# A change to a kernel

A Trainium2 kernel in Tile for eight cores. Each change is traced through the code before it is run; then its result is given, and at the end why.

## The reference

~~~python
import math
import jax, jax.numpy as jnp
from jax import lax
import numpy as np
D_MODEL = 1024
BATCH = 1
SEQ = 512
DEPTH = 2
N_MIXERS = 2
SSM_GROUP = 16
SSM_GROUPS = D_MODEL // SSM_GROUP
SSM_STATE = 64
CONV_WIDTH = 3
FFN_HIDDEN = ((8 * D_MODEL + 3 * 256 - 1) // (3 * 256)) * 256
N_SSM_LAYERS = (DEPTH + 1) // 2
N_CONV_LAYERS = DEPTH // 2
RMS_EPS = 1e-6
DT_MIN = 1e-3
DT_MAX = 1e-1
kernel_name = "hybrid_s5_shortconv_adaln"
def rms_norm(x, g):
    x32 = x.astype(jnp.float32)
    y = x32 * lax.rsqrt(jnp.mean(x32 * x32, axis=-1, keepdims=True) + RMS_EPS)
    return (y * g.astype(jnp.float32)).astype(x.dtype)
def modulate(h, shift, scale):
    return h * (1.0 + scale) + shift
def _ssm_combine(e1, e2):
    a1r, a1i, b1r, b1i = e1
    a2r, a2i, b2r, b2i = e2
    ar = a2r * a1r - a2i * a1i
    ai = a2r * a1i + a2i * a1r
    br = a2r * b1r - a2i * b1i + b2r
    bi = a2r * b1i + a2i * b1r + b2i
    return (ar, ai, br, bi)
def s5_mixer(h, a_re, a_im, log_step, b_re, b_im, c_re, c_im, d, w_out):
    bsz, seqlen, _ = h.shape
    f32 = jnp.float32
    u = h.astype(f32).reshape(bsz, seqlen, SSM_GROUPS, SSM_GROUP)
    lr = jnp.minimum(a_re.astype(f32), -1e-4)
    li = a_im.astype(f32)
    dt = jnp.exp(log_step.astype(f32))[:, None]
    mag = jnp.exp(lr * dt)
    abr = mag * jnp.cos(li * dt)
    abi = mag * jnp.sin(li * dt)
    den = lr * lr + li * li
    qr = ((abr - 1.0) * lr + abi * li) / den
    qi = (abi * lr - (abr - 1.0) * li) / den
    br, bim = b_re.astype(f32), b_im.astype(f32)
    bbar_re = qr[..., None] * br - qi[..., None] * bim
    bbar_im = qr[..., None] * bim + qi[..., None] * br
    bu_re = jnp.einsum('blgh,gph->blgp', u, bbar_re)
    bu_im = jnp.einsum('blgh,gph->blgp', u, bbar_im)
    a_r = jnp.broadcast_to(abr[None, None], (1, seqlen, SSM_GROUPS, SSM_STATE))
    a_i = jnp.broadcast_to(abi[None, None], (1, seqlen, SSM_GROUPS, SSM_STATE))
    _, _, xr, xi = lax.associative_scan(_ssm_combine, (a_r, a_i, bu_re, bu_im), axis=1)
    y = (jnp.einsum('ghp,blgp->blgh', c_re.astype(f32), xr)
         - jnp.einsum('ghp,blgp->blgh', c_im.astype(f32), xi))
    y = y.reshape(bsz, seqlen, D_MODEL) + d.astype(f32) * h.astype(f32)
    y = jax.nn.gelu(y).astype(h.dtype)
    val, gate = jnp.split(y @ w_out, 2, axis=-1)
    return val * jax.nn.sigmoid(gate)
def short_conv_mixer(h, w_in, conv_w, w_out):
    bg, cg, v = jnp.split(h @ w_in, 3, axis=-1)
    cv = cg * v
    conv = lax.conv_general_dilated(
        cv, conv_w[:, None, :].astype(cv.dtype), window_strides=(1,),
        padding=[(CONV_WIDTH - 1, 0)], dimension_numbers=('NWC', 'WIO', 'NWC'),
        feature_group_count=D_MODEL)
    return (bg * conv) @ w_out
def swiglu(h, w_in, w_out):
    g, u = jnp.split(h @ w_in, 2, axis=-1)
    return (jax.nn.silu(g) * u) @ w_out
def setup_float32(seed: int = 0) -> dict:
    key = jax.random.key(0)
    ks = jax.random.split(key, 24)
    D, G, P, H, F = D_MODEL, SSM_GROUPS, SSM_STATE, SSM_GROUP, FFN_HIDDEN
    nrm = jax.random.normal
    x = nrm(ks[0], (BATCH, SEQ, D), jnp.float32)
    c = nrm(ks[1], (BATCH, D), jnp.float32)
    norm1_g = 1.0 + 0.02 * nrm(ks[2], (DEPTH, D), jnp.float32)
    norm2_g = 1.0 + 0.02 * nrm(ks[3], (DEPTH, D), jnp.float32)
    w_ada = 0.5 * D ** -0.5 * nrm(ks[4], (DEPTH, D, 6 * D), jnp.float32)
    b_ada = 0.01 * nrm(ks[5], (DEPTH, 6 * D), jnp.float32)
    n_idx = jnp.arange(P, dtype=jnp.float32)
    ssm_a_re = -0.5 + 0.01 * nrm(ks[6], (N_SSM_LAYERS, G, P), jnp.float32)
    ssm_a_im = math.pi * n_idx + 0.01 * nrm(ks[7], (N_SSM_LAYERS, G, P), jnp.float32)
    ssm_log_step = jax.random.uniform(ks[8], (N_SSM_LAYERS, G), jnp.float32,
                                      math.log(DT_MIN), math.log(DT_MAX))
    ssm_b_re = (2 * H) ** -0.5 * nrm(ks[9], (N_SSM_LAYERS, G, P, H), jnp.float32)
    ssm_b_im = (2 * H) ** -0.5 * nrm(ks[10], (N_SSM_LAYERS, G, P, H), jnp.float32)
    ssm_c_re = (2 * P) ** -0.5 * nrm(ks[11], (N_SSM_LAYERS, G, H, P), jnp.float32)
    ssm_c_im = (2 * P) ** -0.5 * nrm(ks[12], (N_SSM_LAYERS, G, H, P), jnp.float32)
    ssm_d = nrm(ks[13], (N_SSM_LAYERS, D), jnp.float32)
    ssm_w_out = D ** -0.5 * nrm(ks[14], (N_SSM_LAYERS, D, 2 * D), jnp.float32)
    conv_w_in = D ** -0.5 * nrm(ks[15], (N_CONV_LAYERS, D, 3 * D), jnp.float32)
    conv_w = CONV_WIDTH ** -0.5 * nrm(ks[16], (N_CONV_LAYERS, CONV_WIDTH, D), jnp.float32)
    conv_w_out = D ** -0.5 * nrm(ks[17], (N_CONV_LAYERS, D, D), jnp.float32)
    w_ffn_in = D ** -0.5 * nrm(ks[18], (DEPTH, D, 2 * F), jnp.float32)
    w_ffn_out = F ** -0.5 * nrm(ks[19], (DEPTH, F, D), jnp.float32)
    final_g = 1.0 + 0.02 * nrm(ks[20], (D,), jnp.float32)
    return {"x": x, "c": c, "norm1_g": norm1_g, "norm2_g": norm2_g,
            "w_ada": w_ada, "b_ada": b_ada,
            "ssm_a_re": ssm_a_re, "ssm_a_im": ssm_a_im, "ssm_log_step": ssm_log_step,
            "ssm_b_re": ssm_b_re, "ssm_b_im": ssm_b_im,
            "ssm_c_re": ssm_c_re, "ssm_c_im": ssm_c_im,
            "ssm_d": ssm_d, "ssm_w_out": ssm_w_out,
            "conv_w_in": conv_w_in, "conv_w": conv_w, "conv_w_out": conv_w_out,
            "w_ffn_in": w_ffn_in, "w_ffn_out": w_ffn_out, "final_g": final_g}
def reference_float32(x, c, norm1_g, norm2_g, w_ada, b_ada,
              ssm_a_re, ssm_a_im, ssm_log_step, ssm_b_re, ssm_b_im,
              ssm_c_re, ssm_c_im, ssm_d, ssm_w_out,
              conv_w_in, conv_w, conv_w_out,
              w_ffn_in, w_ffn_out, final_g):
    c_act = jax.nn.silu(c)
    for i in range(DEPTH):
        mods = c_act @ w_ada[i] + b_ada[i]
        sh1, sc1, g1, sh2, sc2, g2 = [m[:, None, :] for m in jnp.split(mods, 6, axis=-1)]
        h = modulate(rms_norm(x, norm1_g[i]), sh1, sc1)
        j = i // N_MIXERS
        if i % N_MIXERS == 0:
            mix = s5_mixer(h, ssm_a_re[j], ssm_a_im[j], ssm_log_step[j],
                           ssm_b_re[j], ssm_b_im[j], ssm_c_re[j], ssm_c_im[j],
                           ssm_d[j], ssm_w_out[j])
        else:
            mix = short_conv_mixer(h, conv_w_in[j], conv_w[j], conv_w_out[j])
        x = x + g1 * mix
        h = modulate(rms_norm(x, norm2_g[i]), sh2, sc2)
        x = x + g2 * swiglu(h, w_ffn_in[i], w_ffn_out[i])
    return rms_norm(x, final_g)
_drawn_inputs = setup_float32
def setup_float32(seed=0):
    import zlib
    import numpy as np
    out = dict(_drawn_inputs(seed))
    spreads = {}
    factors = {'norm1_g': 4.748,
     'norm2_g': 6.627,
     'b_ada': 3.072,
     'ssm_a_re': 64.0,
     'ssm_a_im': 51.432,
     'ssm_log_step': 58.864,
     'ssm_b_re': 64.0,
     'ssm_b_im': 64.0,
     'ssm_c_re': 64.0,
     'ssm_c_im': 64.0,
     'final_g': 8.783}
    for name, (base, spread) in spreads.items():
        noise = np.random.default_rng([zlib.crc32(name.encode()), seed]).standard_normal(out[name].shape)
        drawn = base * np.exp(spread * noise) if base else spread * noise
        out[name] = __import__('jax').numpy.asarray(drawn.astype(out[name].dtype))
    for name, factor in factors.items():
        out[name] = (out[name] * factor).astype(out[name].dtype)
    return out
def setup_inputs():
    return {k: jnp.asarray(v).astype(jnp.bfloat16) for k, v in setup_float32(0).items()}
def reference(**inputs):
    out = reference_float32(**{k: v.astype(jnp.float32) for k, v in inputs.items()})
    return jax.tree.map(lambda v: v.astype(jnp.bfloat16), out)
~~~

## The kernel

This version passes the check below. Parts that the changes do not touch are left out, as marked.

~~~python
from contextlib import ExitStack
import concourse.bass as bass
from concourse import mybir
F32 = mybir.dt.float32
BF16 = mybir.dt.bfloat16
AF = mybir.ActivationFunctionType
ALU = mybir.AluOpType
D = 1024
L = 512
H = 2
TH = L // H
FS = 352
FT = (128, 128, 96)
T = 8
NC = L // T
CH = NC // H
MAGIC = 12582912.0
TWO_PI = 6.283185307179586
C1 = 6.28125
C2 = 0.0019350051879882812
C3 = TWO_PI - C1 - C2
EPS = 1e-6
def input_shard_spec():
    c = ("core_a", "core_b", "hbm")
    return {
# ... lines 26 to 40 left out
def kernel(tc, ins, outs):
    nc = tc.nc
    out = outs[0]
    v, s, g, te, sy = nc.vector, nc.scalar, nc.gpsimd, nc.tensor, nc.sync
    pid = sy.partition_id()
# ... lines 46 to 52 left out
    ):
        ep_cm = tc.sbuf_pool(name="early", bufs=1)
        ep = ep_cm.__enter__()
        def psum(shape, dt=F32, name="ps"):
            return pp.tile(shape, dt, name=name, tag="ps")
        rowsA = cp.tile([33, 128], BF16, name="rowsA")
        rowsB = cp.tile([12, 128], BF16, name="rowsB")
        ls42 = cp.tile([4, 2], BF16, name="ls42")
        sy.dma_start(out=rowsA[0:8, :], in_=ins["c"].rearrange("o (k p) -> (o k) p", p=128))
        xt = ep.tile([128, 4, D], BF16, name="xt")
        xo = wp.tile([128, 4, 128], BF16, name="xo")
        xv = ins["x"][0].rearrange("(t p) d -> p t d", p=128)
        wada = wp.tile([128, 2, 6, 8, 128], BF16, name="wada")
        adav = ins["w_ada"].rearrange("l (k p) (m c) -> p l m k c", p=128, m=6)
        def load_ada(l, m):
            sy.dma_start(out=wada[:, l, m], in_=adav[:, l, m, :, bass.ds(own, 128)])
        for t in range(4):
            s.dma_start(out=xt[:, t], in_=xv[:, t])
        g.dma_start(out=ls42[:], in_=ins["ssm_log_step"][0].rearrange("(q e) -> q e", e=2))
        g.dma_start(out=rowsB[4:8, :], in_=ins["ssm_a_re"][0].rearrange("(q e) p -> q (e p)", e=2))
        g.dma_start(out=rowsB[8:12, :], in_=ins["ssm_a_im"][0].rearrange("(q e) p -> q (e p)", e=2))
        load_ada(0, 0)
        load_ada(0, 1)
        sy.dma_start(out=xo[:], in_=xv[:, :, bass.ds(own, 128)])
        sy.dma_start(
            out=rowsA[8:20, :],
            in_=ins["b_ada"].rearrange("l (m c) -> (l m) c", m=6)[:, bass.ds(own, 128)],
        )
        for i, (nm, n) in enumerate((("norm1_g", 2), ("norm2_g", 2))):
            g.dma_start(out=rowsA[20 + 2 * i : 22 + 2 * i, :], in_=ins[nm][:, :])
        g.dma_start(out=rowsA[24:25, :], in_=ins["ssm_d"][:, :])
        g.dma_start(out=rowsA[25:28, :], in_=ins["conv_w"][0])
        g.dma_start(out=rowsA[28:29, :], in_=ins["final_g"].rearrange("(o c) -> o c", o=1))
        Br = cp.tile([128, 4, 16], BF16, name="Br")
        Bi = cp.tile([128, 4, 16], BF16, name="Bi")
        Cin = ep.tile([128, 2, 2, 64], BF16, name="Cin")
        g.dma_start(out=Br[:], in_=ins["ssm_b_re"][0].rearrange("(q e) p h -> (e p) q h", e=2))
        g.dma_start(out=Bi[:], in_=ins["ssm_b_im"][0].rearrange("(q e) p h -> (e p) q h", e=2))
        for r, nm in enumerate(("ssm_c_re", "ssm_c_im")):
            cv_ = ins[nm][0].rearrange("g h p -> (g h) p")
            for e in range(2):
                g.dma_start(out=Cin[:, r, e, :], in_=cv_)
        for m in range(2, 6):
            load_ada(0, m)
        wglu = wp.tile([128, 8, 2, 128], BF16, name="wglu")
        gv = ins["ssm_w_out"][0].rearrange("(k p) (m c) -> p k m c", p=128, m=2)
        for m in range(2):
            sy.dma_start(out=wglu[:, :, m, :], in_=gv[:, :, m, bass.ds(own, 128)])
        wfi = [wp.tile([128, 8, 2, FS], BF16, name="wfi0"), None]
        wfo = [wp.tile([128, 8, 3, 128], BF16, name="wfo0"), None]
        wci = wp.tile([128, 8, 3, 128], BF16, name="wci")
        wco = wp.tile([128, 8, 128], BF16, name="wco")
        def load_ffn(l):
            fv = ins["w_ffn_in"][l].rearrange("(k p) (m c) -> p k m c", p=128, m=2)
            for m in range(2):
                sy.dma_start(out=wfi[l][:, :, m, :], in_=fv[:, :, m, bass.ds(pid * FS, FS)])
            for kt in range(3):
                r = FT[kt]
                ov = ins["w_ffn_out"][l].rearrange("(r f) c -> f r c", r=8)
                sy.dma_start(out=wfo[l][0:r, :, kt, :], in_=ov[kt * 128 : kt * 128 + r])
        load_ada(1, 0)
        load_ada(1, 1)
        load_ada(1, 3)
        load_ada(1, 4)
        load_ffn(0)
        cvv = ins["conv_w_in"][0].rearrange("(k p) (m c) -> p k m c", p=128, m=3)
        for m in range(3):
            sy.dma_start(out=wci[:, :, m, :], in_=cvv[:, :, m, bass.ds(own, 128)])
        load_ada(1, 2)
        sy.dma_start(out=wco[:], in_=ins["conv_w_out"][0].rearrange("(k p) c -> p k c", p=128))
        load_ada(1, 5)
        ident_f = cp.tile([128, 128], F32, name="ident_f")
        ident = cp.tile([128, 128], BF16, name="ident")
        ones_f = cp.tile([128, 128], F32, name="ones_f")
        ones_b = cp.tile([128, 1], BF16, name="ones_b")
        mhalf = cp.tile([128, 4], F32, name="mhalf")
        mult = cp.tile([128, 74], F32, name="mult")
        g.memset(ones_f[:], 1.0)
        g.memset(ones_b[:], 1.0)
        g.memset(mhalf[:], -0.5)
        g.affine_select(out=ident_f[:], in_=ones_f[:], pattern=[[1, 128]], compare_op=ALU.is_equal,
                        fill=0.0, base=0, channel_multiplier=-1)
        g.tensor_copy(out=ident[:], in_=ident_f[:])
        g.iota(mult[:, 0:9], pattern=[[1, 9]], base=0, channel_multiplier=0, allow_small_or_imprecise_dtypes=True)
        g.memset(mult[:, 9:10], 0.5)
        g.iota(mult[:, 10:74], pattern=[[8, 64]], base=0, channel_multiplier=0, allow_small_or_imprecise_dtypes=True)
        v.tensor_copy(out=rowsB[0:4, :].rearrange("q (e p) -> q e p", e=2),
                      in_=ls42[:].unsqueeze(2).to_broadcast([4, 2, 64]))
        psB = psum([128, 12], BF16)
        te.transpose(psB[:], rowsB[:], ident[0:12, 0:12])
        colB = cp.tile([128, 12], F32, name="colB")
        v.tensor_copy(out=colB[:], in_=psB[:])
        psA = psum([128, 29], BF16)
        te.transpose(psA[:, 0:8], rowsA[0:8, :], ident[0:8, 0:8])
        cact = cp.tile([128, 8], BF16, name="cact")
        dt = cp.tile([128, 4], F32, name="dt")
        s.activation(out=dt[:], in_=colB[:, 0:4], func=AF.Exp)
        s.activation(out=cact[:], in_=psA[:, 0:8], func=AF.Silu)
        psA2 = psum([128, 29], BF16)
        te.transpose(psA2[:], rowsA[0:29, :], ident[0:29, 0:29])
        colA = cp.tile([128, 29], F32, name="colA")
        v.tensor_copy(out=colA[:], in_=psA2[:])
        def t4(name):
            return cp.tile([128, 4], F32, name=name)
# ... lines 157 to 166 left out
        NM = 74
        ang = ep.tile([128, 2, 4, NM], F32, name="ang")
        rnd = ep.tile([128, 2, 4, NM], F32, name="rnd")
        trig = ep.tile([128, 2, 4, NM], F32, name="trig")
# ... lines 171 to 176 left out
        earg = cp.tile([128, 4, 9], F32, name="earg")
        v.tensor_tensor(out=earg[:], in0=mult[:, 0:9].unsqueeze(1).to_broadcast([128, 4, 9]),
                        in1=xx[:].unsqueeze(2).to_broadcast([128, 4, 9]), op=ALU.mult)
        mag = cp.tile([128, 4, 9], F32, name="mag")
# ... lines 181 to 184 left out
        A = cp.tile([128, 2, 4, 9], F32, name="A")
# ... lines 186 to 209 left out
        Bb = cp.tile([128, 2, 4, 16], F32, name="Bb")
        m1 = cp.tile([128, 4, 16], F32, name="m1")
        m2 = cp.tile([128, 4, 16], F32, name="m2")
# ... lines 213 to 218 left out
        BS = ep.tile([128, 2, 9, 4, 2, 16], BF16, name="BS")
        g.memset(BS[:].rearrange("p a b c d e -> p (a b c d e)"), 0.0)
        p1 = ep.tile([128, 8, 4, 16], F32, name="p1")
        p2 = ep.tile([128, 8, 4, 16], F32, name="p2")
        p3 = ep.tile([128, 8, 4, 16], F32, name="p3")
        p4 = ep.tile([128, 8, 4, 16], F32, name="p4")
        def bpow(a):
            return a[:, :, 0:8].rearrange("p q j -> p j q").unsqueeze(3).to_broadcast([128, 8, 4, 16])
        def bb(r):
            return Bb[:, r].unsqueeze(1).to_broadcast([128, 8, 4, 16])
        v.tensor_tensor(out=p1[:], in0=bb(0), in1=bpow(Are), op=ALU.mult)
# ... lines 230 to 236 left out
        BT = ep.tile([128, 2, 8, 128], BF16, name="BT")
# ... lines 238 to 243 left out
        CT = cp.tile([128, 2, 4, 16], F32, name="CT")
# ... lines 245 to 250 left out
        CC = ep.tile([128, 2, 9, 4, 2, 16], BF16, name="CC")
        g.memset(CC[:].rearrange("p a b c d e -> p (a b c d e)"), 0.0)
        def cpow(a):
            return a.rearrange("p q j -> p j q").unsqueeze(3).to_broadcast([128, 9, 4, 16])
        def cb(r):
            return CT[:, r].unsqueeze(1).to_broadcast([128, 9, 4, 16])
        c1, c2, c3, c4 = (ep.tile([128, 9, 4, 16], F32, name=f"cc{i}", tag=f"p{i + 1}") for i in range(4))
        nAre = cp.tile([128, 4, 9], F32, name="nAre")
# ... lines 259 to 267 left out
        KB = ep.tile([128, 8, 128], BF16, name="KB")
# ... lines 269 to 279 left out
        rho = ep.tile([128, 2, 4, NC], F32, name="rho")
# ... lines 281 to 285 left out
        mods = cp.tile([128, 12], F32, name="mods")
        def ada(l, m):
            i = l * 6 + m
            pm = psum([128, 1])
            for k in range(8):
                te.matmul(pm[:], lhsT=wada[:, l, m, k, :], rhs=cact[:, k : k + 1], start=(k == 0), stop=(k == 7))
            v.tensor_tensor(out=mods[:, i : i + 1], in0=pm[:], in1=colA[:, 8 + i : 9 + i], op=ALU.add)
        def mod(l, m):
            return mods[:, l * 6 + m : l * 6 + m + 1]
        def aff(dst, l, m, gcol):
            v.scalar_tensor_tensor(out=dst, in0=mod(l, m), scalar=1.0, in1=colA[:, gcol : gcol + 1],
                                   op0=ALU.add, op1=ALU.mult)
        ssq = cp.tile([128, 4], F32, name="ssq")
        junk = ep.tile([128, 2, D], BF16, name="junk")
# ... lines 300 to 307 left out
        a0 = cp.tile([128, 1], F32, name="a0")
        aff(a0[:], 0, 1, 20)
        rs0 = cp.tile([128, 4], F32, name="rs0")
        v.tensor_scalar(out=rs0[:], in0=ssq[:], scalar1=1.0 / D, scalar2=EPS, op0=ALU.mult, op1=ALU.add)
        g.tensor_tensor(out=rs0[:], in0=rs0[:], in1=mhalf[:], op=ALU.pow)
        xs = cp.tile([128, 4, 128], BF16, name="xs")
# ... lines 314 to 317 left out
        hT = ep.tile([128, T, NC], BF16, name="hT")
        v.tensor_scalar(out=hT[:], in0=px[:].rearrange("p a b -> p (a b)").rearrange("p (c t) -> p t c", t=T),
                        scalar1=a0[:], scalar2=mod(0, 0), op0=ALU.mult, op1=ALU.add)
        xr = [cp.tile([128, L], F32, name=f"xr{i}") for i in range(4)]
# ... lines 322 to 324 left out
        s.copy(out=xr[0][:], in_=px2[:].rearrange("p a b -> p (a b)"))
        FW = 128 + 2
        src, dst, names = {}, {}, []
        def xbuf(n, ss, ds_, dt, share=None, ssrc=None):
            names.append(n)
            src[n] = ssrc if ssrc is not None else xp.tile(ss, dt, name=f"s_{n}")
            dst[n] = dst[share] if share else xp.tile(ds_, dt, name=f"d_{n}")
        xbuf("md", [128, 3], [128, 8, 3], F32)
        for h in range(H):
# ... lines 334 to 340 left out
            xbuf(f"fin{h}", [128, FW], [128, 8, FW], F32)
        uniq = list({id(t): t for t in dst.values()}.values())
        with tc.collective(replica_groups=[list(range(8))], sems=len(names),
                           shared_outs=[t[:] for t in uniq]) as cc:
            sem = dict(zip(names, cc.sems))
            def send(n):
                inc = cc.remote_dma_broadcast_einops(dst[n][:], src[n][:], remote_sem=sem[n], repeat="R p f -> S p R f")
                cc.wait_inc(sem[n], inc, acquire=[dst[n][:]])
            Y = psum([128, T, NC])
            for j in range(T):
                te.matmul(Y[:, j:T, :], lhsT=KB[:, j, :], rhs=hT[:, 0 : T - j, :], start=(j == 0), stop=False,
                          skip_group_check=True)
            T1 = ep.tile([128, 2, 4, NC], F32, name="T1", tag="p1")
            T2 = ep.tile([128, 2, 4, NC], F32, name="T2", tag="p2")
            for q in range(4):
                qs = slice(32 * q, 32 * q + 32)
                Sq = psum([128, 2, NC])
                for r in range(2):
                    for t in range(T):
                        te.matmul(Sq[:, r, :], lhsT=BT[qs, r, T - 1 - t, :], rhs=hT[qs, t, :],
                                  start=(t == 0), stop=(t == T - 1))
                v.tensor_tensor(out=T1[:, :, q], in0=Sq[:], in1=cosT[:, q].unsqueeze(1).to_broadcast([128, 2, NC]), op=ALU.mult)
                v.tensor_tensor(out=T2[:, :, q], in0=Sq[:], in1=sinT[:, q].unsqueeze(1).to_broadcast([128, 2, NC]), op=ALU.mult)
            W = ep.tile([128, 2, 4, NC], F32, name="W", tag="p3")
            v.tensor_tensor(out=W[:, 0], in0=T1[:, 0], in1=T2[:, 1], op=ALU.add)
            v.tensor_tensor(out=W[:, 1], in0=T1[:, 1], in1=T2[:, 0], op=ALU.subtract)
            V = ep.tile([128, 2, 4, NC], F32, name="V", tag="p4")
            v.tensor_tensor_scan(out=V[:].rearrange("p a b c -> p (a b c)"), data0=rho[:].rearrange("p a b c -> p (a b c)"),
                                 data1=W[:].rearrange("p a b c -> p (a b c)"), initial=0.0, op0=ALU.mult, op1=ALU.add)
            U1 = ep.tile([128, 2, 4, NC], F32, name="U1", tag="p1")
            U2 = ep.tile([128, 2, 4, NC], F32, name="U2", tag="p2")
            v.tensor_tensor(out=U1[:], in0=V[:], in1=cosT.unsqueeze(1).to_broadcast([128, 2, 4, NC]), op=ALU.mult)
            g.tensor_tensor(out=U2[:], in0=V[:], in1=sinT.unsqueeze(1).to_broadcast([128, 2, 4, NC]), op=ALU.mult)
            X = ep.tile([128, 2, 4, NC + 1], BF16, name="X")
            g.memset(X[:, :, :, 0:1], 0.0)
            v.tensor_tensor(out=X[:, 0, :, 1:], in0=U1[:, 0], in1=U2[:, 1], op=ALU.subtract)
            v.tensor_tensor(out=X[:, 1, :, 1:], in0=U1[:, 1], in1=U2[:, 0], op=ALU.add)
            for h in range(H):
                for q in range(4):
                    qs = slice(32 * q, 32 * q + 32)
                    for t in range(T):
                        for r in range(2):
                            te.matmul(Y[qs, t, h * CH : (h + 1) * CH],
                                      lhsT=CC[:, r, t + 1, q].rearrange("p a b -> p (a b)"),
                                      rhs=X[:, r, q, h * CH : (h + 1) * CH], start=False,
                                      stop=True, skip_group_check=True)
            for h in range(H):
                s.activation(out=src[f"y{h}"][:].rearrange("p (c t) -> p t c", t=T), in_=Y[:, :, h * CH : (h + 1) * CH],
                             func=AF.Gelu_apprx_tanh)
                send(f"y{h}")
            ep_cm.__exit__(None, None, None)
            kp = stack.enter_context(tc.sbuf_pool(name="work", bufs=2, reuse_waits="tile"))
            wl = stack.enter_context(tc.sbuf_pool(name="late", bufs=1, reuse_waits="tile"))
            wfi[1] = wl.tile([128, 8, 2, FS], BF16, name="wfi1")
            wfo[1] = wl.tile([128, 8, 3, 128], BF16, name="wfo1")
            load_ffn(1)
            for m in range(2, 6):
                ada(0, m)
            for m in (0, 1, 3, 4, 2, 5):
                ada(1, m)
            norms = ((0, 4, 3, 22), (1, 1, 0, 21), (1, 4, 3, 23))
            for i, (l, ms, mb, gc) in enumerate(norms):
                v.tensor_copy(out=src["md"][:, i : i + 1], in_=mod(l, mb))
            send("md")
            g1h = cp.tile([128, 1], F32, name="g1h")
            v.tensor_scalar_mul(out=g1h[:], in0=mod(0, 2), scalar1=0.5)
            av = cp.tile([128, 3], F32, name="av")
            gav = cp.tile([128, 3], F32, name="gav")
# ... lines 409 to 412 left out
            xa_ = [cp.tile([128, L], F32, name=f"xa{i}") for i in range(2)]
            s.activation(out=xa_[0][:], in_=xr[0][:], func=AF.Copy, scale=av[:, 0:1])
            shb = cp.tile([128, 3, 8], BF16, name="shb")
            for i in range(3):
                v.tensor_copy(out=shb[:, i], in_=dst["md"][:, :, i])
            def bias_of(w, ni, cols, name):
                b = cp.tile([128, len(cols)], F32, name=name)
                pb = psum([128, len(cols)])
                v.memset(pb[:], 0.0)
                for i, (m, c0, cn) in enumerate(cols):
                    for k in range(8):
                        te.matmul(pb[0:cn, i : i + 1], lhsT=w[:, k, m, c0 : c0 + cn], rhs=shb[:, ni, k : k + 1],
                                  start=(k == 0), stop=(k == 7), skip_group_check=True)
                v.tensor_copy(out=b[:], in_=pb[:])
                return b
            fcols = [(m, 128 * i, FT[i]) for i in range(3) for m in range(2)]
            bf = [None, None]
            bf[0] = bias_of(wfi[0], 0, fcols, "bf0")
            def rms_rows(sname):
                rs = kp.tile([128, 2], F32, name="rs")
                v.reduce_sum(out=rs[:], in_=dst[sname][:].rearrange("p r t -> p t r"), axis=mybir.AxisListType.X)
                v.tensor_scalar(out=rs[:], in0=rs[:], scalar1=1.0 / D, scalar2=EPS, op0=ALU.mult, op1=ALU.add)
                g.tensor_tensor(out=rs[:], in0=rs[:], in1=mhalf[:, 0:2], op=ALU.pow)
                dg = kp.tile([128, 2, 128], F32, name="dg")
                v.tensor_tensor(out=dg[:], in0=ident_f[:].unsqueeze(1).to_broadcast([128, 2, 128]),
                                in1=rs[:].unsqueeze(2).to_broadcast([128, 2, 128]), op=ALU.mult)
                pr = psum([128, TH])
                te.matmul(pr[:], lhsT=ones_f[:], rhs=dg[:].rearrange("p a b -> p (a b)"), start=True, stop=True)
                rb = kp.tile([128, TH], F32, name="rb")
                s.copy(out=rb[:], in_=pr[:])
                return rb
            def mm8(w, xa, c0, cn, m):
                p = psum([128, TH])
                for k in range(8):
                    te.matmul(p[0:cn], lhsT=w[:, k, m, c0 : c0 + cn], rhs=xa[:, k, :], start=(k == 0), stop=(k == 7))
                return p
            def ffn_in(l, h, xname, sname, b):
                xa = dst[xname]
                rb = None
                for i in range(3):
                    n = FT[i]
                    pg = mm8(wfi[l], xa, 128 * i, n, 0)
                    pu = mm8(wfi[l], xa, 128 * i, n, 1)
                    if rb is None:
                        rb = rms_rows(sname)
                    an = f"a{l}{i}{h}"
                    tg = kp.tile([128, TH], F32, name="tg")
                    v.tensor_tensor(out=tg[0:n], in0=pg[0:n], in1=rb[0:n], op=ALU.mult)
                    sg = kp.tile([128, TH], F32, name="sg")
                    s.activation(out=sg[0:n], in_=tg[0:n], func=AF.Silu, bias=b[0:n, 2 * i : 2 * i + 1])
                    tu = kp.tile([128, TH], F32, name="tu")
                    v.tensor_tensor(out=tu[0:n], in0=pu[0:n], in1=rb[0:n], op=ALU.mult)
                    v.scalar_tensor_tensor(out=src[an][:], in0=tu[0:n], scalar=b[0:n, 2 * i + 1 : 2 * i + 2],
                                           in1=sg[0:n], op0=ALU.add, op1=ALU.mult)
                    send(an)
            def residual(i, pz, h):
                hs = slice(h * TH, (h + 1) * TH)
                xn, sn = f"x{i + 1}{h}", f"s{i + 1}{h}"
                xb = xa_[i % 2]
                v.scalar_tensor_tensor(out=src[xn][:], in0=pz, scalar=gav[:, i : i + 1], in1=xb[:, hs], op0=ALU.mult, op1=ALU.add)
                send(xn)
                v.scalar_tensor_tensor(out=xr[i + 1][:, hs], in0=pz, scalar=gates[i], in1=xr[i][:, hs], op0=ALU.mult, op1=ALU.add)
                sq = kp.tile([128, TH], BF16, name="sq")
                s.activation(out=sq[:], in_=xr[i + 1][:, hs], func=AF.Square)
                pst = psum([128, 2])
                for t in range(2):
                    te.matmul(pst[:, t : t + 1], lhsT=sq[:, t * 128 : t * 128 + 128], rhs=ones_b[:], start=True, stop=True)
                v.tensor_copy(out=src[sn][:], in_=pst[:])
                send(sn)
                if i < 2:
                    s.activation(out=xa_[(i + 1) % 2][:, hs], in_=xr[i + 1][:, hs], func=AF.Copy, scale=av[:, i + 1 : i + 2])
            for h in range(H):
                ya = dst[f"y{h}"]
                pg = mm8(wglu, ya, 0, 128, 1)
                pv = mm8(wglu, ya, 0, 128, 0)
                tg = kp.tile([128, TH], F32, name="tg")
                s.activation(out=tg[:], in_=pg[:], func=AF.Tanh, scale=0.5)
                mix = kp.tile([128, TH], F32, name="mix")
                v.scalar_tensor_tensor(out=mix[:], in0=tg[:], scalar=1.0, in1=pv[:], op0=ALU.add, op1=ALU.mult)
                residual(0, mix[:], h)
            for h in range(H):
                ffn_in(0, h, f"x1{h}", f"s1{h}", bf[0])
            for h in range(H):
                po = psum([128, TH])
                for i in range(3):
                    for r in range(8):
                        te.matmul(po[:], lhsT=wfo[0][0 : FT[i], r, i, :], rhs=dst[f"a0{i}{h}"][:, r, :],
                                  start=(i == 0 and r == 0), stop=(i == 2 and r == 7))
                residual(1, po[:], h)
            bc = bias_of(wci, 1, [(m, 0, 128) for m in range(3)], "bc")
            bf[1] = bias_of(wfi[1], 2, fcols, "bf1")
            dgw = cp.tile([128, 3, 128], BF16, name="dgw")
            for j in range(3):
                v.tensor_scalar_mul(out=dgw[:, j], in0=ident_f[:], scalar1=colA[:, 25 + j : 26 + j])
            cvb = cp.tile([128, L + 2], BF16, name="cvb")
            v.memset(cvb[:, 0:2], 0.0)
            tbs = []
            for h in range(H):
                xa = dst[f"x2{h}"]
                pcg = mm8(wci, xa, 0, 128, 1)
                pvv = mm8(wci, xa, 0, 128, 2)
                rb = rms_rows(f"s2{h}")
                pbg = mm8(wci, xa, 0, 128, 0)
                tcg = kp.tile([128, TH], F32, name="tg")
                v.tensor_tensor(out=tcg[:], in0=pcg[:], in1=rb[:], op=ALU.mult)
                scg = kp.tile([128, TH], F32, name="sg")
                s.activation(out=scg[:], in_=tcg[:], func=AF.Identity, bias=bc[:, 1:2])
                tv = kp.tile([128, TH], F32, name="tu")
                v.tensor_tensor(out=tv[:], in0=pvv[:], in1=rb[:], op=ALU.mult)
                v.scalar_tensor_tensor(out=cvb[:, 2 + h * TH : 2 + (h + 1) * TH], in0=tv[:], scalar=bc[:, 2:3],
                                       in1=scg[:], op0=ALU.add, op1=ALU.mult)
                tb = kp.tile([128, TH], F32, name="mix")
                v.tensor_tensor(out=tb[:], in0=pbg[:], in1=rb[:], op=ALU.mult)
                pcv = psum([128, TH])
                for j in range(3):
                    te.matmul(pcv[:], lhsT=dgw[:, j], rhs=cvb[:, h * TH + j : h * TH + j + TH], start=(j == 0), stop=(j == 2))
                v.scalar_tensor_tensor(out=src[f"cv{h}"][:], in0=tb[:], scalar=bc[:, 0:1], in1=pcv[:],
                                       op0=ALU.add, op1=ALU.mult)
                send(f"cv{h}")
            dgg = kp.tile([128, 2, 128], F32, name="dg")
            for j, col in enumerate((mod(1, 5), colA[:, 28:29])):
                v.tensor_scalar_mul(out=dgg[:, j], in0=ident_f[:], scalar1=col)
            pgr = psum([128, 256])
            te.matmul(pgr[:], lhsT=ones_f[:], rhs=dgg[:].rearrange("p a b -> p (a b)"), start=True, stop=True)
            grow = cp.tile([128, 2, 128], F32, name="grow")
            s.copy(out=grow[:].rearrange("p a b -> p (a b)"), in_=pgr[:])
            for i in range(3):
                n = FT[i]
                v.tensor_tensor(out=wfo[1][0:n, :, i, :], in0=wfo[1][0:n, :, i, :],
                                in1=grow[0:n, 0].unsqueeze(1).to_broadcast([n, 8, 128]), op=ALU.mult)
            for h in range(H):
                ca = dst[f"cv{h}"]
                po = psum([128, TH])
                for k in range(8):
                    te.matmul(po[:], lhsT=wco[:, k], rhs=ca[:, k, :], start=(k == 0), stop=(k == 7))
                residual(2, po[:], h)
            for h in range(H):
                ffn_in(1, h, f"x3{h}", f"s3{h}", bf[1])
            for h in range(H):
                po = psum([128, 2, 128])
                for t in range(2):
                    ts = slice(h * TH + t * 128, h * TH + t * 128 + 128)
                    te.matmul(po[:, t], lhsT=xr[3][:, ts], rhs=ident_f[:], start=True, stop=False, skip_group_check=True)
                    for i in range(3):
                        for r in range(8):
                            te.matmul(po[:, t], lhsT=dst[f"a1{i}{h}"][:, r, t * 128 : t * 128 + 128],
                                      rhs=wfo[1][0 : FT[i], r, i, :], start=False, stop=(i == 2 and r == 7),
                                      skip_group_check=True)
                fs = src[f"fin{h}"]
                q4 = kp.tile([128, 128], BF16, name="q4")
                for t in range(2):
                    s.activation(out=q4[:], in_=po[:, t], func=AF.Square, accum_out=fs[:, 128 + t : 129 + t])
                v.tensor_tensor(out=fs[:, 0:128].bitcast(BF16).rearrange("p (a b) -> p a b", a=2), in0=po[:],
                                in1=grow[:, 1].unsqueeze(1).to_broadcast([128, 2, 128]), op=ALU.mult)
                send(f"fin{h}")
            for h in range(H):
                fd = dst[f"fin{h}"]
                tot = kp.tile([128, 2], F32, name="tot")
                v.reduce_sum(out=tot[:], in_=fd[:, :, 128:130].rearrange("p r t -> p t r"),
# ... lines 572 to 574 left out
                for t in range(2):
                    ot = kp.tile([128, 8, 128], BF16, name="ot")
                    zin = fd[:, :, t * 64 : t * 64 + 64].bitcast(BF16)
                    r0 = h * TH + t * 128
                    ov = out[0, r0 : r0 + 128, :]
                    if t == 0:
                        v.tensor_scalar_mul(out=ot[:], in0=zin, scalar1=tot[:, t : t + 1])
                        sy.dma_start(out=ov, in_=ot[:].rearrange("p a b -> p (a b)"))
                    else:
                        s.activation(out=ot[:], in_=zin, func=AF.Copy, scale=tot[:, t : t + 1])
                        s.dma_start(out=ov, in_=ot[:].rearrange("p a b -> p (a b)"))
~~~

## The check

Each version is built for the chip and then run in the instruction-level simulator with its race detector on. The run must end, and the outputs must be finite and agree with the reference within bounds. A version can fail by a data race, a semaphore race, a deadlock, NaN or inf, wrong values, a read of memory that it has not written, or a refusal by the build. The simulator fills memory that was never written with NaN and refuses most reads of bytes that still belong to an earlier tile. Tile gives a tile its slot at its first write; tiles of one tag take their slots in the order in which the code first writes them, while other ready work may be reordered; a deadlock over slots is found when the kernel is built.

## Change 1, to the kernel above

~~~diff
--- before.py
+++ after.py
@@ -102,14 +102,23 @@
         wfo = [wp.tile([128, 8, 3, 128], BF16, name="wfo0"), None]
         wci = wp.tile([128, 8, 3, 128], BF16, name="wci")
         wco = wp.tile([128, 8, 128], BF16, name="wco")
+        def load_fi(l, m, after=False):
+            fv = ins["w_ffn_in"][l].rearrange("(k p) (m c) -> p k m c", p=128, m=2)
+            for k in range(0, 8, 4):
+                if after:
+                    v.memset(wfi[l][:, k : k + 4, m, 0:1], 0.0)
+                sy.dma_start(out=wfi[l][:, k : k + 4, m, :], in_=fv[:, k : k + 4, m, bass.ds(pid * FS, FS)])
+        def load_fo(l, kt, after=False):
+            r = FT[kt]
+            if after:
+                v.memset(wfo[l][0:r, :, kt, 0:1], 0.0)
+            ov = ins["w_ffn_out"][l].rearrange("(r f) c -> f r c", r=8)
+            sy.dma_start(out=wfo[l][0:r, :, kt, :], in_=ov[kt * 128 : kt * 128 + r])
         def load_ffn(l):
-            fv = ins["w_ffn_in"][l].rearrange("(k p) (m c) -> p k m c", p=128, m=2)
             for m in range(2):
-                sy.dma_start(out=wfi[l][:, :, m, :], in_=fv[:, :, m, bass.ds(pid * FS, FS)])
+                load_fi(l, m)
             for kt in range(3):
-                r = FT[kt]
-                ov = ins["w_ffn_out"][l].rearrange("(r f) c -> f r c", r=8)
-                sy.dma_start(out=wfo[l][0:r, :, kt, :], in_=ov[kt * 128 : kt * 128 + r])
+                load_fo(l, kt)
         load_ada(1, 0)
         load_ada(1, 1)
         load_ada(1, 3)
@@ -388,12 +397,13 @@
                 s.activation(out=src[f"y{h}"][:].rearrange("p (c t) -> p t c", t=T), in_=Y[:, :, h * CH : (h + 1) * CH],
                              func=AF.Gelu_apprx_tanh)
                 send(f"y{h}")
+            warm = cp.tile([128, 1], F32, name="warm")
+            s.activation(out=warm[:], in_=ones_f[:, 0:1], func=AF.Silu)
             ep_cm.__exit__(None, None, None)
             kp = stack.enter_context(tc.sbuf_pool(name="work", bufs=2, reuse_waits="tile"))
             wl = stack.enter_context(tc.sbuf_pool(name="late", bufs=1, reuse_waits="tile"))
             wfi[1] = wl.tile([128, 8, 2, FS], BF16, name="wfi1")
             wfo[1] = wl.tile([128, 8, 3, 128], BF16, name="wfo1")
-            load_ffn(1)
             for m in range(2, 6):
                 ada(0, m)
             for m in (0, 1, 3, 4, 2, 5):
@@ -427,7 +437,10 @@
                 return b
             fcols = [(m, 128 * i, FT[i]) for i in range(3) for m in range(2)]
             bf = [None, None]
-            bf[0] = bias_of(wfi[0], 0, fcols, "bf0")
+            def heat(n):
+                ph = psum([128, 512], F32, name="ph")
+                for _ in range(n):
+                    te.matmul(ph[:], lhsT=ident[:], rhs=wglu[:, 0:2].rearrange("p a b c -> p (a b c)"), start=True, stop=True)
             def rms_rows(sname):
                 rs = kp.tile([128, 2], F32, name="rs")
                 v.reduce_sum(out=rs[:], in_=dst[sname][:].rearrange("p r t -> p t r"), axis=mybir.AxisListType.X)
@@ -446,13 +459,18 @@
                 for k in range(8):
                     te.matmul(p[0:cn], lhsT=w[:, k, m, c0 : c0 + cn], rhs=xa[:, k, :], start=(k == 0), stop=(k == 7))
                 return p
-            def ffn_in(l, h, xname, sname, b):
+            def ffn_in(l, h, xname, sname, b, hooks=()):
                 xa = dst[xname]
                 rb = None
+                hooks = dict(hooks)
                 for i in range(3):
                     n = FT[i]
                     pg = mm8(wfi[l], xa, 128 * i, n, 0)
+                    if 2 * i in hooks:
+                        hooks[2 * i]()
                     pu = mm8(wfi[l], xa, 128 * i, n, 1)
+                    if 2 * i + 1 in hooks:
+                        hooks[2 * i + 1]()
                     if rb is None:
                         rb = rms_rows(sname)
                     an = f"a{l}{i}{h}"
@@ -474,13 +492,18 @@
                 v.scalar_tensor_tensor(out=xr[i + 1][:, hs], in0=pz, scalar=gates[i], in1=xr[i][:, hs], op0=ALU.mult, op1=ALU.add)
                 sq = kp.tile([128, TH], BF16, name="sq")
                 s.activation(out=sq[:], in_=xr[i + 1][:, hs], func=AF.Square)
-                pst = psum([128, 2])
-                for t in range(2):
-                    te.matmul(pst[:, t : t + 1], lhsT=sq[:, t * 128 : t * 128 + 128], rhs=ones_b[:], start=True, stop=True)
-                v.tensor_copy(out=src[sn][:], in_=pst[:])
-                send(sn)
                 if i < 2:
                     s.activation(out=xa_[(i + 1) % 2][:, hs], in_=xr[i + 1][:, hs], func=AF.Copy, scale=av[:, i + 1 : i + 2])
+                def stat():
+                    pst = psum([128, 2])
+                    for t in range(2):
+                        te.matmul(pst[:, t : t + 1], lhsT=sq[:, t * 128 : t * 128 + 128], rhs=ones_b[:], start=True, stop=True)
+                    s.copy(out=src[sn][:], in_=pst[:])
+                    send(sn)
+                return stat
+            stats = []
+            pgv = []
+            heat(6)
             for h in range(H):
                 ya = dst[f"y{h}"]
                 pg = mm8(wglu, ya, 0, 128, 1)
@@ -489,30 +512,33 @@
                 s.activation(out=tg[:], in_=pg[:], func=AF.Tanh, scale=0.5)
                 mix = kp.tile([128, TH], F32, name="mix")
                 v.scalar_tensor_tensor(out=mix[:], in0=tg[:], scalar=1.0, in1=pv[:], op0=ALU.add, op1=ALU.mult)
-                residual(0, mix[:], h)
-            for h in range(H):
-                ffn_in(0, h, f"x1{h}", f"s1{h}", bf[0])
+                stats.append(residual(0, mix[:], h))
+            stats[0]()
+            bf[0] = bias_of(wfi[0], 0, fcols, "bf0")
+            load_fi(1, 0, after=True)
+            load_fi(1, 1, after=True)
+            heat(3)
+            ffn_in(0, 0, "x10", "s10", bf[0], [(0, stats[1])])
+            ffn_in(0, 1, "x11", "s11", bf[0])
+            load_fo(1, 0, after=True)
+            stats = []
             for h in range(H):
                 po = psum([128, TH])
                 for i in range(3):
                     for r in range(8):
                         te.matmul(po[:], lhsT=wfo[0][0 : FT[i], r, i, :], rhs=dst[f"a0{i}{h}"][:, r, :],
                                   start=(i == 0 and r == 0), stop=(i == 2 and r == 7))
-                residual(1, po[:], h)
+                    if h == 1 and i == 0:
+                        stats[0]()
+                stats.append(residual(1, po[:], h))
+                load_fo(1, 1 + h, after=True)
             bc = bias_of(wci, 1, [(m, 0, 128) for m in range(3)], "bc")
-            bf[1] = bias_of(wfi[1], 2, fcols, "bf1")
             dgw = cp.tile([128, 3, 128], BF16, name="dgw")
             for j in range(3):
                 v.tensor_scalar_mul(out=dgw[:, j], in0=ident_f[:], scalar1=colA[:, 25 + j : 26 + j])
             cvb = cp.tile([128, L + 2], BF16, name="cvb")
             v.memset(cvb[:, 0:2], 0.0)
-            tbs = []
-            for h in range(H):
-                xa = dst[f"x2{h}"]
-                pcg = mm8(wci, xa, 0, 128, 1)
-                pvv = mm8(wci, xa, 0, 128, 2)
-                rb = rms_rows(f"s2{h}")
-                pbg = mm8(wci, xa, 0, 128, 0)
+            def conv_gate(h, pcg, pvv, rb):
                 tcg = kp.tile([128, TH], F32, name="tg")
                 v.tensor_tensor(out=tcg[:], in0=pcg[:], in1=rb[:], op=ALU.mult)
                 scg = kp.tile([128, TH], F32, name="sg")
@@ -521,14 +547,30 @@
                 v.tensor_tensor(out=tv[:], in0=pvv[:], in1=rb[:], op=ALU.mult)
                 v.scalar_tensor_tensor(out=cvb[:, 2 + h * TH : 2 + (h + 1) * TH], in0=tv[:], scalar=bc[:, 2:3],
                                        in1=scg[:], op0=ALU.add, op1=ALU.mult)
-                tb = kp.tile([128, TH], F32, name="mix")
-                v.tensor_tensor(out=tb[:], in0=pbg[:], in1=rb[:], op=ALU.mult)
+            def conv_out(h, pbg, rb):
                 pcv = psum([128, TH])
                 for j in range(3):
                     te.matmul(pcv[:], lhsT=dgw[:, j], rhs=cvb[:, h * TH + j : h * TH + j + TH], start=(j == 0), stop=(j == 2))
+                tb = kp.tile([128, TH], F32, name="mix")
+                v.tensor_tensor(out=tb[:], in0=pbg[:], in1=rb[:], op=ALU.mult)
                 v.scalar_tensor_tensor(out=src[f"cv{h}"][:], in0=tb[:], scalar=bc[:, 0:1], in1=pcv[:],
                                        op0=ALU.add, op1=ALU.mult)
                 send(f"cv{h}")
+            xa, xb_ = dst["x20"], dst["x21"]
+            pcg = mm8(wci, xa, 0, 128, 1)
+            stats[1]()
+            pvv = mm8(wci, xa, 0, 128, 2)
+            rb = rms_rows("s20")
+            pbg = mm8(wci, xa, 0, 128, 0)
+            conv_gate(0, pcg, pvv, rb)
+            pcg1 = mm8(wci, xb_, 0, 128, 1)
+            conv_out(0, pbg, rb)
+            pvv1 = mm8(wci, xb_, 0, 128, 2)
+            rb1 = rms_rows("s21")
+            pbg1 = mm8(wci, xb_, 0, 128, 0)
+            conv_gate(1, pcg1, pvv1, rb1)
+            bf[1] = bias_of(wfi[1], 2, fcols, "bf1")
+            conv_out(1, pbg1, rb1)
             dgg = kp.tile([128, 2, 128], F32, name="dg")
             for j, col in enumerate((mod(1, 5), colA[:, 28:29])):
                 v.tensor_scalar_mul(out=dgg[:, j], in0=ident_f[:], scalar1=col)
@@ -536,24 +578,34 @@
             te.matmul(pgr[:], lhsT=ones_f[:], rhs=dgg[:].rearrange("p a b -> p (a b)"), start=True, stop=True)
             grow = cp.tile([128, 2, 128], F32, name="grow")
             s.copy(out=grow[:].rearrange("p a b -> p (a b)"), in_=pgr[:])
-            for i in range(3):
+            def fold_out(i):
                 n = FT[i]
                 v.tensor_tensor(out=wfo[1][0:n, :, i, :], in0=wfo[1][0:n, :, i, :],
                                 in1=grow[0:n, 0].unsqueeze(1).to_broadcast([n, 8, 128]), op=ALU.mult)
+            fold_out(0)
+            stats = []
             for h in range(H):
                 ca = dst[f"cv{h}"]
                 po = psum([128, TH])
                 for k in range(8):
                     te.matmul(po[:], lhsT=wco[:, k], rhs=ca[:, k, :], start=(k == 0), stop=(k == 7))
-                residual(2, po[:], h)
-            for h in range(H):
-                ffn_in(1, h, f"x3{h}", f"s3{h}", bf[1])
+                stats.append(residual(2, po[:], h))
+                if h == 0:
+                    heat(2)
+                    stats[0]()
+                else:
+                    fold_out(1)
+            heat(3)
+            ffn_in(1, 0, "x30", "s30", bf[1], [(0, stats[1])])
+            fold_out(2)
+            ffn_in(1, 1, "x31", "s31", bf[1])
             for h in range(H):
                 po = psum([128, 2, 128])
                 for t in range(2):
                     ts = slice(h * TH + t * 128, h * TH + t * 128 + 128)
                     te.matmul(po[:, t], lhsT=xr[3][:, ts], rhs=ident_f[:], start=True, stop=False, skip_group_check=True)
-                    for i in range(3):
+                for i in range(3):
+                    for t in range(2):
                         for r in range(8):
                             te.matmul(po[:, t], lhsT=dst[f"a1{i}{h}"][:, r, t * 128 : t * 128 + 128],
                                       rhs=wfo[1][0 : FT[i], r, i, :], start=False, stop=(i == 2 and r == 7),
~~~

### Trace

1. The hunks, in order.
 - `load_fi`/`load_fo`: the FFN loads become helpers. `wfi` goes in k-halves of 4, and `after=True` adds a one-column vector memset before each DMA.
 - A `warm` tile [128,1] F32 with a Silu from `ones_f`. The early `load_ffn(1)` is removed.
 - `heat(n)`: matmuls into a [128,512] F32 PSUM tile of tag "ps". `bf[0]` moves later.
 - `ffn_in` gains `hooks`. `residual` returns `stat`, whose copy from `pst` moves from vector to scalar.
 - Stage 0 and FFN 0 are re-sequenced, with `load_fi(1,·)` and `load_fo(1,·)` placed among them.
 - The conv stage is split into `conv_gate`/`conv_out`. `bf[1]` moves between the second gate and the second output.
 - The `wfo[1]` fold is split into `fold_out(i)`.
 - The final accumulation into `po` [128,2,128] changes from t-then-i to i-then-t, after both opening matmuls.

2. Loads of layer 1. Does the split still cover `wfi[1]`? `range(0, 8, 4)` gives k = 0 and 4, so `[:, 0:4, m]` and `[:, 4:8, m]`, for m = 0 and 1. Together these are all 8 × 2 × 352 columns. The memset `wfi[l][:, k : k + 4, m, 0:1]` writes column 0 only, and the DMA on the same slice follows as a tracked write after write, so the weights survive. `load_fo` is called with kt 0, then 1 + h = 1 and 2, rows 128, 128, 96. Rows 96 to 127 of kt 2 stay unwritten, but `fold_out(2)` uses `[0:n]` with n = 96, and the last matmuls use `[0 : FT[i]]`.

3. First readers of those weights. `bf[1] = bias_of(wfi[1], 2, ...)` and `ffn_in(1, ...)` come after both `load_fi(1, ·)` calls. `fold_out(0)` comes after `load_fo(1, 0)`, `fold_out(1)` and `fold_out(2)` after their loads, and all three after `grow` is written. Each fold runs once. The final matmuls come after `fold_out(2)`. Reads follow writes in every case.

4. `warm` and `heat`. `ones_f` is written by `g.memset(ones_f[:], 1.0)` before the Silu, and `warm` is read by nobody. `wglu[:, 0:2]` is [128,2,2,128] bf16, which flattens to 512 columns; `ident` is bf16 [128,128]. The output is 512 fp32 = 2048 bytes, exactly one bank. Every matmul has `start=True, stop=True`, so nothing accumulates, and no reader waits on `ph`.

5. Is `sq` (2 slots, tag from "work") overwritten before a deferred `stat` reads it? Stage 0 writes sq for h = 0 and h = 1 into the two slots. `stats[0]()` reads the first and the hook at key 0 reads the second, both before `residual(1, ...)` runs. In stage 1, `stats[0]()` runs inside h = 1 at i = 0 and `stats[1]()` after `pcg`. Stage 2 takes its two new sq tiles after that; its stats run at h = 0 and in the hook of `ffn_in(1, 0, ...)`. At no point does a third sq wait for a stat written later. Each closure holds its own `sq` and `sn`, since they are locals of `residual`.

6. Sends and their readers. `s10` is sent by `stats[0]()` before `rms_rows("s10")`. `s11` is sent by the hook in `ffn_in(0,0)`, before `ffn_in(0,1)` reads it. `s20` is sent in the h = 1 loop and `s21` after `pcg`, ahead of `rms_rows("s20")` and `rms_rows("s21")`. `s30` and `s31` follow the same form. Each name still has one send and its own semaphore from `dict(zip(names, cc.sems))`. Which destinations share bytes is in left-out lines; the printed data chain still puts, for example, any `cv0` send after all cores' `x20`, which needs their reads of `y0` to be over.

7. PSUM slots in the conv stage. Tile order is pcg, pst, pvv, pr, pbg, pcg1, pcv, pvv1, pr1, pbg1, the bias tile, pcv. pcg and pvv are released by `conv_gate(0)`, which needs rb, so pr needs a third live slot. pst is filled and copied out by itself before pvv. Across `conv_out(0)` the live ones are pbg, pcg1 and pcv. Across `bf[1]` they are pbg1 and the bias tile, then pcv joins. That is three at most, the number the former conv stage already held (pcg, pvv, pr), so no cycle over slots appears. `rb` and `rb1` fill the two slots of tag rb, and both are consumed before `ffn_in(1, 0)` asks for one.

8. `cvb` for the split convolution: `conv_out(0)` reads `cvb[:, j : j + 256]`, columns 0 to 257; columns 0 and 1 are memset and 2 to 257 come from `conv_gate(0)`. `conv_out(1)` reads 256 to 513, the upper part written by `conv_gate(1)` before it. `s.copy(out=src[sn][:], in_=pst[:])` is a legal ScalarE read of PSUM.

9. The last hunk, for h = 0. `po` is [128,2,128] F32: 1024 bytes per partition, in one bank. The new issue sequence on TensorE is:
 - `te.matmul(po[:, 0], lhsT=xr[3][:, ts], rhs=ident_f[:], start=True, stop=False, ...)`;
 - the same into `po[:, 1]`, `start=True`;
 - i = 0, t = 0, r = 0 into `po[:, 0]`, `start=False`; seven more r;
 - i = 0, t = 1; then i = 1 and i = 2 alike.

 Does `po[:, 0]` still hold its residual as a summand? The Trainium skill's PSUM page states that a matmul with the first flag clears the written bits over the whole 2 KiB bank on every quadrant it writes, whichever bytes it covers, and that a later unflagged matmul overwrites where a bit is clear. TensorE writes land in issue order.

10. Following the bits by hand. After the first opening matmul, columns 0–127 are set and hold the transposed `xr[3]`. The second clears the bank's bits on all four quadrants, then sets 128–255 only. Columns 0–127 keep their data with clear bits. At i = 0, t = 0, r = 0, `start=False` meets clear bits: the product of `a10` slice 0 and `wfo[1]` replaces the residual and sets the bits. The r = 1..7 and i = 1, 2 products then add normally. So `po[:, 0]` ends as the gated FFN sum without `xr[3]`; `po[:, 1]` is correct.

 In the older order, the t = 1 start came after all 24 accumulations of t = 0, when clearing bits changed no data. `skip_group_check=True` is set on these calls, so the group check is switched off for them.

11. Effect downstream. `po[:, 0]` feeds the Square with `accum_out=fs[:, 128 + t : 129 + t]` and the gain multiply, and goes out in `fin`. Rows with t = 0, that is 0–127 and 256–383 of 512, become the normalised FFN branch alone. The normalisation rescales but cannot restore the missing `x`. All values stay finite.

12. Weighing. The loads, deferred statistics, sends, slots and conv split close on their quoted lines. The reordered accumulation loses the residual on half of the rows, on every schedule, because PE order is fixed. No build fault or hang was found ahead of it. The forecast is finite outputs that disagree with the reference; the remaining doubt is whether the simulator clears bits over the whole bank.

Verdict before the run: it gives wrong values (chance of passing: 6 in 100).

### Result

The version gave wrong values.

~~~text
AssertionError: relative error 8.580670e-01 > 2e-2
assert 0.8580670025006703 < 0.02
~~~

## Trying a fix

Steps 9 and 10 found this fault: relative error 8.580670e-01, against the bound 2e-2, follows from the second opening matmul's `start=True` clearing the bits of `po[:, 0]`. A repair must clear the bank once per `po`, while keeping the i-then-t order.

~~~diff
--- before.py
+++ after.py
@@ -604,5 +604,5 @@
                 for t in range(2):
                     ts = slice(h * TH + t * 128, h * TH + t * 128 + 128)
-                    te.matmul(po[:, t], lhsT=xr[3][:, ts], rhs=ident_f[:], start=True, stop=False, skip_group_check=True)
+                    te.matmul(po[:, t], lhsT=xr[3][:, ts], rhs=ident_f[:], start=(t == 0), stop=False, skip_group_check=True)
                 for i in range(3):
                     for t in range(2):
~~~

The t = 0 opening clears the whole bank and sets columns 0 to 127. The t = 1 opening then meets clear bits on 128 to 255 and overwrites there, so both residuals stay as summands. This needs the two openings in program order. No tile, slot or semaphore is added. A smaller wrong value elsewhere, hidden by the large error, is the remaining risk and looks unlikely. Chance of passing: 90 in 100.

The patched version passed the check.

The pass confirms that the second flag was the fault. The patch cures it, keeps the i-then-t order, and gives up nothing; no other printed place needs mending. It was not run on a chip. "A repair must clear the bank once per `po`" is too strong: zeroing `po` by a vector memset and using no `start=True` is also sound on trn2. The deferred statistics, moved loads and conv split were tested only together, so none is proven alone.

## Why change 1 failed

The deciding rule is that of the Trainium skill's PSUM page: a first-flag matmul clears the written bits, not the data, over the whole bank on the quadrants it writes, and an unflagged matmul overwrites where the bit is clear. Before the change all 24 products of t = 0 preceded the start of t = 1, which protected these lines. A chip would be harmed too, by that page's trn2 measurements (not run here).

The trace in hindsight. Steps 9 and 10 decided it, and both hold. Recounted, 8 × 3 = 24 products per t and rows 0–127 and 256–383 stand.

Step 7's "three at most" holds as the number of slots that the code order needs, not as a bound on what is live at run time. Its list leaves out `pbg`, which in the former and in the new conv stage is written before the gate reads `pcg` and `pvv`. `pr` is copied out ahead of `pbg` in the code, so three slots are enough; where a fourth is free, `pbg` may be written before that copy, and four are live.

Step 6 rested partly on left-out lines about shared destinations, and step 7 on an unprinted PSUM slot count. The result settles the doubt whether the simulator clears bits beyond the columns written: the patched version, which differs only in that one flag, passed. That pass also supports the closures on slots, sends and deferred statistics for the simulator.

To carry over. When a change interleaves accumulation groups that share one PSUM bank and quadrant, check that no group's start matmul falls between another group's start and its last unflagged matmul, especially where `skip_group_check=True` is set.
